# A change to a kernel

A Trainium2 kernel in raw Bass. Each change is traced through the code before it is run; then its result is given, and at the end why.

## The inputs

From the reference program:

~~~python
D_MODEL = 1024
BATCH = 1
SEQ = 256
DEPTH = 1
CONV_DIM = 512
CONV_WIDTH = 31
GLA_HEADS = 4
GLA_DK = 128
GLA_DV = 256
GLA_LOWRANK = 16
GLA_TAU = 16.0
GLA_CHUNK = 64
QK_DIM = GLA_HEADS * GLA_DK
V_DIM = GLA_HEADS * GLA_DV
N_BRANCH = 2
N_GROUPS = 4
EXPERTS_PER_GROUP = 8
N_EXPERTS = N_GROUPS * EXPERTS_PER_GROUP
TOP_K = 2
D_EXPERT = 512
EPS = 1e-6
N_MOD = 6
IN_SIZES = (2 * CONV_DIM, QK_DIM, QK_DIM, V_DIM, V_DIM, GLA_LOWRANK, N_BRANCH * D_MODEL)
IN_DIM = 2 * CONV_DIM + 2 * QK_DIM + 2 * V_DIM + GLA_LOWRANK + N_BRANCH * D_MODEL
ATTN_GROUPS = ((128, 1), (512, 4), (2048, 16))
N_ATTN_GROUPS = len(ATTN_GROUPS)
HEADS_PER_GROUP = 6
ATTN_HEADS = N_ATTN_GROUPS * HEADS_PER_GROUP
HEAD_DIM = 64
ATTN_WIDTH = ATTN_HEADS * HEAD_DIM
ATTN_OUT_WIDTH = HEADS_PER_GROUP * HEAD_DIM
REL_BUCKETS = 32
REL_MAX_DISTANCE = 2048
POOL_WINDOWS = (2, 4, 8, 16)
POOL_WIDTH = D_MODEL
POOL_GROUP = POOL_WIDTH // len(POOL_WINDOWS)
SSD_INNER = D_MODEL
SSD_HEAD_DIM = 64
def setup_inputs(seed=0):
    out = dict(first_inputs(seed))
    for name, value in second_inputs(seed + 1).items():
        if name != "x":
            out[name + "_2"] = value
    return out
def setup_inputs(seed=0):
    import zlib
    import numpy as np
    out = dict(_drawn_inputs(seed))
    spreads = {}
    factors = {'g_norm1': 3.339,
     'b_dw': 8.0,
     'g_conv_ln': 6.402,
     'b_conv_ln': 8.0,
     'b_conv_pw': 8.0,
     'b_a2': 8.0,
     'g_gla_norm': 6.684,
     'g_norm2': 2.878,
     'b_router_g': 8.0,
     'b_router_e': 8.0,
     'rel_bias_2': 7.733,
     'ln1_g_2': 3.582,
     'b_gate_2': 8.0,
     'ssd_conv_b_2': 4.74,
     'ssd_norm_w_2': 6.52,
     'ln2_g_2': 4.694,
     'ffn_conv_b_2': 4.837,
     'final_g_2': 25.873,
     'ssd_d_2': 49.206}
    for name, (base, spread) in spreads.items():
        noise = np.random.default_rng([zlib.crc32(name.encode()), seed]).standard_normal(out[name].shape)
        drawn = base * np.exp(spread * noise) if base else spread * noise
        out[name] = __import__('jax').numpy.asarray(drawn.astype(out[name].dtype))
    for name, factor in factors.items():
        out[name] = (out[name] * factor).astype(out[name].dtype)
    return out
~~~

## The kernel

This version passes the check below. Parts that the changes do not touch are left out, as marked.

~~~python
from contextlib import ExitStack
import concourse.bass as bass
from concourse import mybir
import numpy as np
F32 = mybir.dt.float32
F32R = mybir.dt.float32r
U32 = mybir.dt.uint32
ALU = mybir.AluOpType
ACT = mybir.ActivationFunctionType
AX = mybir.AxisListType.X
P = 128
S = 256
# ... lines 13 to 16 left out
SLOT = 2048
NU = 4
UNIT = 1024
WIDE = 4096
# ... lines 21 to 34 left out
    at, out = 0, {}
# ... lines 36 to 48 left out
        at, n = CONST_AT[name]
# ... lines 50 to 82 left out
        self.name, self.sem, self.at, self.count = name, None, {}, 0
    def up(self, label=None, by=1):
        self.count += by
        self.at[label] = self.count
# ... lines 87 to 105 left out
def build(nc, T, out, scratch):
    ctx = ExitStack()
    with ctx:
# ... lines 109 to 112 left out
        ARENA = 40870
        FINE = 12288
        arena = ctx.enter_context(nc.sbuf_tensor("arena", [P, ARENA], F32))
        with nc.sbuf_tensor("fine1", [P, FINE], F32R) as fine1:
            pass
        with nc.sbuf_tensor("above", [P, FINE], F32) as above:
            pass
        fine2 = ctx.enter_context(nc.sbuf_tensor("fine2", [P, FINE], F32R))
        idxb = ctx.enter_context(nc.sbuf_tensor("idxb", [P, 17], U32))
        banks = [ctx.enter_context(nc.psum_tensor(f"bank{i}", [P, 512], F32)) for i in range(8)]
        def shaped(v, *shape):
            names = "abcd"[:len(shape)]
            return v.rearrange(f"p ({' '.join(names)}) -> p {' '.join(names)}", **dict(zip(names, shape)))
        def flat(v):
            names = "abcd"[:len(v.shape) - 1]
            return v.rearrange(f"p {' '.join(names)} -> p ({' '.join(names)})")
        top = [0]
        def buf(n, *shape, at=None):
            if at is None:
                at = top[0]
                top[0] += n
            assert at + n <= ARENA, (at, n)
            v = arena[:, at:at + n]
            return shaped(v, *shape) if shape else v
        def repeat(v, n):
            return v.rearrange("p (o m) -> p o m", o=1).to_broadcast([P, n, v.shape[1]])
        def spread(v, n):
            return v.rearrange("p (m o) -> p m o", o=1).to_broadcast([P, v.shape[1], n])
        ring = [buf(SLOT) for _ in range(NS)]
        xbase = top[0]
        xT = buf(2048, 2, 1024)
        consts = buf(NCONST0)
        cols = buf(NCOLS)
        def col(name, i=0, n=1):
            at = COL_AT[name][0] + i
            return cols[:, at:at + n]
        h = buf(2048, 8, 256)
        u = buf(2048, 8, 256)
        mod = buf(64)
        am = buf(24)
        rstd = buf(256)
        rstd_of = buf(2)
        perm = buf(16, 2, 8)
        aacc_at = top[0]
        aacc = buf(1024, 2, 512)
        base = top[0]
        sq = shaped(flat(xT), 8, 256)
        consts1_at = top[0]
        consts1 = buf(NCONST1)
        cacc = buf(1024, 4, 256)
        sig = buf(1024, 4, 256)
        q_at = top[0]
        q = buf(1024, 4, 256)
        kk = buf(1024, 4, 256)
        v = buf(2048, 2, 1024)
        r = u
        gates = buf(4096, 16, 256)
        cz = buf(8 * 37, 8, 37)
        early_at = ARENA - 3 * WIDE
        assert top[0] <= early_at
        St = buf(3072, 3, 4, 256, at=early_at)
        qb = buf(1024, 4, 256, at=early_at + 3072)
        top[0] = early_at + WIDE
        scr = buf(5120)
        zp = buf(4 * 286, 4, 286)
        bcs = buf(1024, 4, 256)
        tmpm = buf(512)
        small = buf(64)
        attn = buf(1024, 2, 4, 128, at=xbase)
        kdT = buf(1024, 2, 4, 128, at=xbase + 1024)
        a1 = tmpm[:, 0:256]
        oh = shaped(flat(u)[:, 0:1152], 3, 384)
        rep = shaped(scr[:, 0:1152], 3, 384)
        lgT = shaped(scr[:, 2048:3072], 2, 512)
        lx = shaped(scr[:, 3072:4096], 2, 512)
        *es, eb, qe, ke = (scr[:, 1024 * i:1024 * i + 1024] for i in range(5))
        qf, kf, bf = flat(q), flat(kk), flat(bcs)
        dec = small[:, 0:16]
        dec3 = shaped(dec, 4, 4)
        ss = small[:, 16:24]
        rs = small[:, 24:32]
        on = shaped(scr[:, 1024:3072], 2, 1024)
        junk = tmpm[:, 256:512]
        mu = tmpm[:, 0:256]
# ... lines 197 to 203 stand in the diff
            return consts[:, at:at + n] if at < NCONST0 else consts1[:, at - NCONST0:at - NCONST0 + n]
        ident, ones, u128, before = (const(n) for n in ("ident", "ones", "u128", "before"))
        invcnt = shaped(const("invcnt"), 4, 256)
        iota = const("iota")
        down4 = const("down4")
        sel = const("sel")
        eps = col("eps")
        u64 = const("u64")
        masks = shaped(const("masks"), 7, 128).bitcast(U32)
        rtab, wa2 = col("rtab", 0, 18), col("w_a2", 0, 512)
        wr = shaped(col("w_r", 0, 288), 8, 36)
        wa1 = shaped(col("w_a1", 0, 128), 8, 16)
        wdt = shaped(col("w_dt", 0, 128), 8, 16)
        top[0] = base
        lgc = buf(256)
        rt = shaped(buf(256), 2, P)
        gm, wg, mx, oh4, t4, ex, sel8, m8, oi, o1, o2, om, ws, tmp = (rt[:, :, a:a + n] for a, n in (
            (0, 1), (1, 1), (2, 1), (4, 4), (8, 4), (12, 4), (16, 8), (24, 8), (32, 2), (40, 8), (48, 8), (56, 8), (64, 8), (72, 32)))
        comb = buf(64, 2, 32)
        mask = buf(64, 2, 32)
        rank = buf(64, 2, 32)
# ... lines 225 to 246 stand in the diff
        merged = u
        dtx = buf(32)
        dtt = buf(192)
        dx, dl, da, dcs, dd = (dtt[:, 32 * i:32 * i + 32] for i in range(5))
        an = dtt[:, 160:176]
        gate_b = [buf(2048, 8, 256) for _ in range(2)]
        zs = buf(2048, 8, 256)
        p0 = buf(8 * 264, 8, 264)
        base2 = top[0]
        q2 = buf(2304, 9, 256)
        k2 = buf(2304, 9, 256)
        vT = buf(2304, 2, 1152)
        toep = buf(18 * 256, 18, 256)
        scs = [buf(768) for _ in range(2)]
        pTs = [buf(768) for _ in range(2)]
        ya = buf(768, 2, 384)
        yaF = q2[:, 0:3, :]
        sm = buf(64)
        lsum = sm[:, 16:28]
        toep4 = toep.rearrange("p (g h) n -> p g h n", g=3)
        top[0] = base2
        over = top[0]
        top[0] = over + 768
        p1, p2 = (buf(8 * 264, 8, 264) for _ in range(2))
        pd = buf(2048, 8, 256)
        py = shaped(flat(p0)[:, 0:2048], 8, 256)
        xb = buf(12 * 259, 12, 259)
        xc = buf(3072, 12, 256)
        top[0] = over
        xT2 = buf(2048, 2, 1024)
        xd = buf(1024)
        BT = buf(256)
        S0 = buf(1024)
        ys = shaped(flat(xb)[:, 0:2048], 8, 256)
        cbm = buf(256, 2, 128)
        Lbs = [buf(512) for _ in range(2)]
        Cds = [buf(512) for _ in range(2)]
        assert top[0] <= over + 768 + 2 * 2112 + 2048
        top[0] = base2
        hidF = buf(22 * 256, 22, 256)
        NP_ = 4
        pads = [buf(2 * 258, 2, 258) for _ in range(NP_)]
        cv = [buf(512, 2, 256) for _ in range(NP_)]
        hT = buf(2048, 2, 1024)
        final_row = buf(1024)
        last_ss = buf(3)
        pieces, at_piece, loads, load_at = [], {}, [], {}
        def add_load(name, src, kt, n):
            slot = len(loads) % NS
            load_at[name] = len(loads)
            loads.append((shaped(ring[slot][:, 0:kt * n], kt, n), src))
            return loads[-1][0]
        def columns(w, c0, n):
            return w[:, c0:c0 + n].rearrange("(t p) n -> p t n", p=P)
        def add_pieces(name, w, c0, n, some=None):
            for i in some or range((n + 255) // 256):
                width = min(256, n - 256 * i)
                p = Piece(len(pieces), name, i, width)
                p.slot = add_load((name, i), columns(w, c0 + 256 * i, width), KT, width)
                at_piece[name, i] = p.n
                pieces.append(p)
        w_in, w_in2 = T["w_in"][0], T["w_in_2"][0]
        add_pieces("q", w_in, IN1["q"], 512)
        for name, n in (("k", 512), ("gt", 512), ("a", 512), ("r", 1024), ("v", 1024), ("gates", 2048)):
            add_pieces(name, w_in, IN1[name], n)
        w_pw = [add_load(("pw", i), columns(T["w_conv_pw"][0], 512 * i, 512), 4, 512) for i in range(2)]
        add_pieces("gla_o", T["w_gla_o"][0], 0, 1024)
        add_pieces("w_out", T["w_out"][0], 0, 1024)
        LOADS1, PIECES1 = len(loads), len(pieces)
        add_pieces("q2", w_in2, IN2["q"], 1152)
        add_pieces("k2", w_in2, IN2["k"], 1152)
        add_pieces("v2", w_in2, IN2["v"], 1024)
        w_v8 = add_load("v8", columns(w_in2, IN2["v"] + 1024, 128), KT, 128)
        add_pieces("pool", w_in2, IN2["pool"], 1024)
        add_pieces("z", w_in2, IN2["z"], 1024)
        add_pieces("gate0", w_in2, IN2["gates"], 1024)
        add_pieces("xbc", w_in2, IN2["xbc"], 1536)
        add_pieces("gate1", w_in2, IN2["gates"] + 1024, 1024, (0,))
        w_a = [add_load(("w_a", i), columns(T["w_a_2"][0], 512 * i, 512), 3, 512) for i in range(2)]
        w_pool = add_load("pool_w", T["pool_w_2"][0].rearrange("g (t p) n -> p (g t) n", p=P), 8, 256)
        add_pieces("gate1", w_in2, IN2["gates"] + 1024, 1024, (1, 2, 3))
        add_pieces("gate2", w_in2, IN2["gates"] + 2048, 1024)
        add_pieces("w_b", T["w_b_2"][0], 0, 1024)
        add_pieces("w_c", T["w_c_2"][0], 0, 1024)
        add_pieces("w_o", T["w_o_2"][0], 0, 1024)
        add_pieces("up", T["ffn_w_up_2"][0], 0, 5632)
        NPIECES = len(pieces)
        down = T["ffn_w_down_2"][0]
        w_down = [add_load(("down", i), down[256 * i:256 * i + 256, :].rearrange("(t p) n -> p t n", p=P), 2, 1024)
                  for i in range(11)]
        fines = (fine1, fine2)
        x_hi = [shaped(f[:, 0:2048], 8, 256) for f in fines]
        x_lo = [shaped(f[:, 2048:4096], 8, 256) for f in fines]
        w_parts = [[[f[:, 4096 + UNIT * (2 * i + j):4096 + UNIT * (2 * i + j) + UNIT] for j in range(2)] for i in range(NU)]
                   for f in fines]
        FACTOR = dict(q="u1", k="u1", gt="u1", a="u1", r="u1", v="u1", gates="u1", gla_o="og", w_out="merged1",
                      q2="u2", k2="u2", v2="u2", pool="u2", z="u2", gate0="u2", xbc="u2", gate1="u2", gate2="u2",
                      w_b="py", w_c="ys", w_o="merged2", up="u3")
        FIRST = dict(u1="q", og="gla_o", merged1="w_out", u2="q2", py="w_b", ys="w_c", merged2="w_o", u3="up")
        BEFORE = dict(og=("gates", 7), merged1=("gla_o", 3), py=("gate2", 3), ys=("w_b", 3), merged2=("w_c", 3), u3=("w_o", 3))
# ... lines 347 to 358 stand in the diff
            n = 12 * quad + i
            return n % NW, wides[n % NW].rearrange("p (e t n) -> p e t n", e=2, t=4 if i < 8 else 2), n
        def general_of(e0, i):
            n = 96 + 3 * e0 + i
            kt, cs = ((8, 512), (8, 512), (4, 1024))[i]
            at = GENERAL[n % NG]
            return at, shaped(wides[at], kt, cs), n
        x_in, consts_in, cols_in, consts1_in, oh_in = (signal(n) for n in ("x_in", "consts_in", "cols_in", "consts1_in", "oh_in"))
        consts_late, cols_late = signal("consts_late"), signal("cols_late")
        row_out, rep_out, toep_in, final_in = (signal(n) for n in ("bias_row_out", "bias_rows_out", "toep_in", "final_row_in"))
        out_written = [signal(f"out_written{i}") for i in range(4)]
        ada_in = [signal(f"ada_in{i}") for i in range(9)]
        ring_in = [signal(f"ring_in{i}") for i in range(NS)]
        wide_in = [signal(f"wide_in{i}") for i in range(NW)]
        general_in = [signal(f"general_in{i}") for i in range(NW)]
        h_in, ada_row_v, normed, scaled_v, x_lo_v, w_lo_v, out_v = (signal(n) for n in (
            "h_in", "ada_rows_by_vector", "normed", "scaled_by_vector", "x_lo", "w_lo_by_vector", "pieces_out_by_vector"))
        mod_out, logit, cum, decay_v, masked, states_out, conv, lnorm_v, o_norm, og_out = (signal(n) for n in (
            "mod_out", "decay_logits", "cumulated", "decay_by_vector", "masked", "states_out", "conv_taps",
            "layer_norm_by_vector", "o_normed", "o_gated"))
        route, gathered, hid_v, expert_v, general_v, moe_h = (signal(n) for n in (
            "routed", "gathered", "hidden_by_vector", "experts_by_vector", "general_by_vector", "moe_added"))
        dtx_v, biased, soft_v, pT_out, ya_v, dt_v, yaF_out, pooled, conv2_v, ssd_v, ssd_l, ssd_y, ssd_n, ffn_v, down_v, last_v = (
            signal(n) for n in (
                "dt_in", "scores_biased", "maxima", "weights_turned_out", "attention_out", "dt_by_vector", "attention_turned_out",
                "pooled", "conv2_by_vector", "ssd_in_by_vector", "ssd_decay_by_vector", "ssd_out", "ssd_normed", "ffn_conv",
                "down_x_lo_by_vector", "ends_by_vector"))
        cact_on, ada_row_a, sq_a, rstd_a, scaled_a, x_hi_a, w_hi_a, out_a = (signal(n) for n in (
            "cact", "ada_rows_by_scalar", "squared_by_scalar", "rms", "scaled_by_scalar", "x_hi", "w_hi", "pieces_out_by_scalar"))
        rep_on, softplus, decay_a, kd_out, lnorm_a, o_sq, o_norm_a, act_on = (signal(n) for n in (
            "bias_rows", "softplus", "decay_by_scalar", "kd_turned_out", "layer_norm_by_scalar", "o_squared", "o_normed_by_scalar", "activated"))
        uT_out, route_a, silu_a, send_out, hidT_out, expert_a, general_a = (signal(n) for n in (
            "u_turned_out", "routed_by_scalar", "silu_of_experts", "send_turned_out", "hidden_turned_out", "experts_by_scalar",
            "general_by_scalar"))
        gate_sig, exps, dt_a, py_out, xc_on, ssd_a, ssd_e, ssd_q, ffn_a, down_hi, last_a = (signal(n) for n in (
            "gates_on", "weights", "dt_by_scalar", "py_out", "xc_on", "ssd_in_by_scalar", "ssd_decay_by_scalar", "ssd_squared",
            "ffn_silu", "down_x_hi", "ends_by_scalar"))
        fills = signal("fills")
        x_turned, norm_sum, ada_sum, ada_mod, rep_made, products_of, small_made, scores, kd_turned, states, ln_sum, o_made, on_turned, conv_out = (
            signal(n) for n in ("x_turned", "norm_sum", "ada_sum", "ada_mod", "bias_rows_made", "products", "decay_in", "scores", "kd_turned",
                                "states", "layer_norm_sum", "o_made", "o_turned", "conv_out"))
        router, u_turned, gather, up_made, send_turned, hid_turned, down_made, sent, general_t = (signal(n) for n in (
            "router", "u_turned", "gather", "expert_up", "send_turned", "hidden_turned", "expert_down", "sent", "general_products"))
        late, scores2, p_turned, weighed, ya_turned, branch_out, ssd_t, ssd_y_made, down_done, h_turned = (signal(n) for n in (
            "late_columns", "scores2", "weights_turned", "weighed", "attention_turned", "branch_out", "ssd_products", "ssd_y_made",
            "down_products", "h_turned"))
        branch_v = signal("gated_branch")
        squares, perm_out, perm_in = signal("squares_added"), signal("gain_out"), signal("gain_in")
        held = {}
        def bank_of(done, label):
            return banks[held.get((done.name, label), 0)]
        def lo_done(n, half):
            return w_lo_v[n, half]
        def out_of(name):
            return out_v if name in ON_VECTOR else out_a
        def ada_slot(f):
            if f < 8:
                return f, ada_slots[f], None
            if f < 20:
                return (f - 8) % 3, ada_slots[(f - 8) % 3], f - 3 if f >= 11 else f - 8
            if f < 24:
                return (8, 2)[f % 2], ada_slots[(8, 2)[f % 2]], {20: None, 21: 19}.get(f, f - 2)
            return (f - 24) % 3, ada_slots2[(f - 24) % 3], f - 3 if f >= 27 else None
        ADA = (range(0, 4), range(4, 10), range(10, 16))
        def ada_group(j):
            return [g for g in range(3) if j in ADA[g]][0]
        def ada_row(g):
            return ada_row_v if g < 2 else ada_row_a
        def ada_source(f):
            w, c0 = (T["w_ada"][0], 512 * (f // 2)) if f < 24 else (T["w_ada_f"], 512 * (f // 2 - 12))
            return w[512 * (f % 2):512 * (f % 2) + 512, c0:c0 + 512].rearrange("(t p) n -> p t n", p=P)
        LEVEL_PIECES = (3, 3, 2, 2, 2, 2, 2)
        LEVEL_TAPS = (4, 5, 5, 5, 5, 4, 3)
        STATES_AT = 5
        SSD_PIECES = (1, 1, 1, 1, 1, 0, 0, 0)
        heads = [(ic, hh) for ic in range(2) for hh in range(6)]
        ssd_jobs = [(tc, g, hq) for tc in range(2) for g in range(2) for hq in range(2)]
        rows = 18 * 384
        def tensor_program(e):
# ... lines 438 to 450 left out
            def make_first(p, half, bank):
# ... lines 452 to 462 left out
                if half:
                    for kt in range(KT):
                        e.wait_ge(*x_lo_v[name, "tile", kt])
# ... lines 466 to 468 left out
            def make(half_at):
# ... lines 470 to 481 left out
                if first:
                    e.wait_ge(*x_lo_v[FACTOR[p.name], half])
# ... lines 484 to 496 left out
            def advance(name, n):
                for _ in range(n):
                    assert pieces[state["split"] // 2].name == name, (pieces[state["split"] // 2].name, name)
# ... lines 500 to 529 left out
            def norm(i, squares=sq):
# ... lines 531 to 535 left out
                ins.then_inc(*norm_sum.up(i))
# ... lines 537 to 658 left out
            e.wait_ge(*conv["taps"])
# ... lines 660 to 669 left out
            for tc in range(2):
                for g in range(2):
                    bank = misc(og_out, (tc, g))
# ... lines 673 to 678 left out
            e.wait_ge(*act_on["conv"])
# ... lines 680 to 712 left out
            e.matmul(bank[:, 0:256], ones, sq[:, 6, :], start=False, stop=True).then_inc(*norm_sum.up(1))
# ... lines 714 to 737 left out
            e.matmul(bank[:, 0:64], before, flat(mask), start=True, stop=False, skip_group_check=True)
            e.matmul(bank[:, 32:64], ones, mask[:, 0, :], start=False, stop=True, skip_group_check=True).then_inc(*router.up("ranks"))
            def gather_tokens(quad, gs=(0, 1)):
                for g in gs:
                    bank = take(2 + g, gathered, (quad, g))
                    for j in range(4):
                        k = 4 * g + j
                        for tc in range(2):
                            ins = e.matmul(bank[:, j * P:j * P + P], uT[:, tc, k * P:k * P + P],
# ... lines 747 to 753 left out
            for quad in range(8):
# ... lines 755 to 793 left out
                ob = [take(2 + n, (expert_a, expert_v)[n], ("ye", quad)) for n in range(2)]
                e.wait_ge(*hidT_out[quad])
                if quad == 7:
                    for k in range(4):
                        s, _, n = wide_of(quad, 8 + k)
                        slot = shaped(wides[s], 4, 1024)
# ... lines 800 to 819 left out
                for m in range(8):
                    if quad == 0 and m % 2 == 0:
                        take(4 + m // 2, moe_h, m + 1)
                    if m == 0:
                        e.wait_ge(*expert_a["ye", quad])
                    if m == 4:
                        e.wait_ge(*expert_v["ye", quad])
                    if quad == m == 0:
                        e.wait_ge(*mod_out[2])
                    ins = e.matmul(banks[4 + m // 2][:, (m % 2) * 256:(m % 2) * 256 + 256], ye[:, i, m * P:m * P + P],
# ... lines 830 to 833 left out
            with e.If_ne(reg, 0):
# ... lines 835 to 839 left out
                for e0 in range(0, NE, 2):
                    bank = banks[1 + e0 // 2 % 3]
                    if e0 >= 6:
                        e.wait_ge(*general_v["combB", e0 - 6])
# ... lines 844 to 846 left out
                    ins.then_inc(*general_t.up(("combB", e0)))
                e.wait_ge(*general_v["combB", NE - 2])
# ... lines 849 to 1100 left out
        def vector_program(e):
# ... lines 1102 to 1127 left out
            def move_out(p):
# ... lines 1129 to 1135 left out
                elif p.name == "gla_o":
# ... lines 1137 to 1143 left out
                elif p.name == "w_out":
# ... lines 1145 to 1149 left out
                elif p.name == "k2":
# ... lines 1151 to 1153 left out
                elif p.name == "w_b":
# ... lines 1155 to 1157 left out
                elif p.name == "w_c":
# ... lines 1159 to 1161 left out
                elif p.name == "w_o":
# ... lines 1163 to 1165 left out
                elif p.name == "up":
# ... lines 1167 to 1189 left out
            def low_half():
# ... lines 1191 to 1194 left out
                tt(lo, flat(p.slot[:, 4 * half:4 * half + 4, :]), hi.bitcast(F32), ALU.subtract).then_inc(*w_lo_v.up((p.n, half)))
                state["split"] += 1
                flush(NU - 1)
            def advance(name, n):
                for _ in range(2 * n):
                    assert pieces[state["split"] // 2].name == name, (pieces[state["split"] // 2].name, name)
# ... lines 1201 to 1205 left out
            def x_low(name, src, g):
# ... lines 1207 to 1209 left out
                tt(x_lo[ph][:, at, :], src[:, at, :], x_hi[ph][:, at, :].bitcast(F32), ALU.subtract).then_inc(*x_lo_v.up((name, g)))
# ... lines 1211 to 1229 left out
            def norm_split(i, name, g_col):
                ph = int(at_piece[FIRST[name], 0] >= PIECES1)
                for k in range(KT):
# ... lines 1233 to 1235 left out
                    ins.then_inc(*x_lo_v.up((name, "tile", k)))
# ... lines 1237 to 1250 left out
            def rest(k):
                e.wait_ge(*scaled_v[0, k])
                e.wait_ge(*x_hi_a["u1", "tile", k])
                tt(x_lo[0][:, k, :], u[:, k, :], x_hi[0][:, k, :].bitcast(F32), ALU.subtract).then_inc(*x_lo_v.up(("u1", "tile", k)))
# ... lines 1255 to 1305 left out
            def factors(li):
# ... lines 1307 to 1309 left out
                late, early = (slice(m, 2 * m), slice(0, m)) if li else (slice(0, 2 * m), slice(0, 2 * m))
# ... lines 1311 to 1316 left out
                tt(ko[:, :, early], kt[:, :, early], et[:, :, early], ALU.mult).then_inc(*decay_v.up(("k", li)))
            def conv_taps():
                e.wait_ge(*out_v["a", 1])
                e.wait_ge(*fills["zp"])
                for m in range(4):
                    ts(cacc[:, m, :], zp[:, m, 0:256], col("w_dw", m * 31), ALU.mult, col("b_dw", m), ALU.add).then_inc(
                        *conv.up((m, 0)))
                yield
                for j in range(1, 31):
                    for m in range(4):
                        e.wait_ge(*conv[m, j - 1])
                        stt(cacc[:, m, :], zp[:, m, j:j + 256], col("w_dw", m * 31 + j), cacc[:, m, :], ALU.mult, ALU.add).then_inc(
                            *conv.up((m, j) if j < 30 or m < 3 else "taps"))
# ... lines 1330 to 1333 left out
            for li in range(7):
# ... lines 1335 to 1355 left out
                if li == STATES_AT:
# ... lines 1357 to 1360 left out
                    tt(flat(qb), qf, eb, ALU.mult).then_inc(*decay_v.up("qb"))
# ... lines 1362 to 1404 left out
            for tc in range(2):
                for g in range(2):
                    e.wait_ge(*on_turned[tc, g])
                    e.wait_ge(*act_on["r", g])
                    for j in range(4):
                        m = 4 * g + j
                        ins = stt(r[:, m, tc * P:tc * P + P], bank_of(og_out, (tc, g))[:, j * P:j * P + P], col("g_gla_norm", m),
                                  r[:, m, tc * P:tc * P + P], ALU.mult, ALU.mult)
                    ins.then_inc(*og_out.up((tc, g)))
            e.wait_ge(*act_on["gates", 1])
            for m0 in range(0, 8, 2):
# ... lines 1416 to 1423 left out
                elif m0 < 6:
                    x_low("og", r, m0 // 2 - 1)
            e.wait_ge(*act_on["gates", 3])
# ... lines 1427 to 1514 left out
            for quad in range(8):
# ... lines 1516 to 1539 left out
                e.tensor_copy(ye[:, i, 512:1024], banks[3][:, :]).then_inc(*expert_v.up(("ye", quad)))
            with e.If_ne(reg, 0):
# ... lines 1542 to 1549 left out
                for e0 in range(0, NE, 2):
                    e.wait_ge(*general_t["combB", e0])
                    e.tensor_copy(combB[:, e0:e0 + 2, :], shaped(banks[1 + e0 // 2 % 3][:, :], 2, 256)).then_inc(
                        *general_v.up(("combB", e0)))
                e.wait_ge(*general_v["combB", NE - 2])
                for x in range(NE):
                    hb = x % 2
                    for g in range(2):
# ... lines 1558 to 1565 left out
                        tt(hv, hv, combB[:, x:x + 1, :].to_broadcast([P, 2, 256]), ALU.mult).then_inc(*general_v.up(("hid", x, g)))
# ... lines 1567 to 1765 left out
            e.wait_ge(*act_on["z", 1])
# ... lines 1767 to 1834 left out
        def scalar_program(e):
# ... lines 1836 to 1838 left out
            def move_out(p):
# ... lines 1840 to 1843 left out
                for j, ps in enumerate(one):
# ... lines 1845 to 1847 left out
                    elif p.name == "k":
                        ins = act(kk[:, m, :], ps, ACT.Copy)
                    elif p.name == "gt":
                        ins = act(sig[:, m, :], ps, ACT.Sigmoid)
                    elif p.name == "r":
                        ins = act(r[:, m, :], ps, ACT.Copy)
                    elif p.name == "gates":
                        ins = act(gates[:, m, :], ps, ACT.Copy)
                    elif p.name == "q2":
                        ins = act(q2[:, m, :], ps, ACT.Copy, scale=0.125)
                    elif p.name == "pool":
                        ins = act(p0[:, m, 8:264], ps, ACT.Copy)
                    elif p.name == "z":
                        ins = act(zs[:, m, :], ps, ACT.Copy)
                    elif p.name in ("gate0", "gate1", "gate2"):
                        i = int(p.name[4])
                        ins = act(gate_b[i % 2][:, m, :], ps, ACT.Identity, bias=col("b_gate_2", 8 * i + m))
                    elif p.name == "xbc":
# ... lines 1866 to 1868 left out
                elif p.name == "v2":
                    ins = act(vT[:, :, c:c + 256], both, ACT.Copy)
                elif p.name == "up":
# ... lines 1872 to 1885 left out
            def high_half():
# ... lines 1887 to 1892 left out
                elif at >= 2 * PIECES1:
                    e.wait_ge(*sent[7])
                hi = w_parts[int(p.n >= PIECES1)][at % NU][0][:, 0:4 * p.width]
                act(hi, flat(p.slot[:, 4 * half:4 * half + 4, :]), ACT.Copy).then_inc(*w_hi_a.up((p.n, half)))
                state["split"] += 1
                flush(NU - 1)
            def advance(name, n):
                for _ in range(2 * n):
                    assert pieces[state["split"] // 2].name == name, (pieces[state["split"] // 2].name, name)
# ... lines 1902 to 1917 left out
            def root(i):
                e.wait_ge(*norm_sum[i])
# ... lines 1920 to 2023 left out
            ins.then_inc(*act_on.up("conv"))
            e.wait_ge(*out_a["r", 3])
            for g in range(2):
                act(r[:, 4 * g:4 * g + 4, :], r[:, 4 * g:4 * g + 4, :], ACT.Silu).then_inc(*act_on.up(("r", g)))
            flush()
            e.wait_ge(*out_a["gates", 7])
            for g in range(4):
                act(gates[:, 4 * g:4 * g + 4, :], gates[:, 4 * g:4 * g + 4, :], ACT.Sigmoid).then_inc(*act_on.up(("gates", g)))
            advance("gla_o", 1)
            for g in range(2):
                e.wait_ge(*og_out[1, g])
                x_high("og", r, g)
# ... lines 2036 to 2050 left out
            for tc in range(2):
                for g in range(2):
                    e.wait_ge(*u_turned[tc, g])
                    act(shaped(uT[:, tc, :], 8, P)[:, :, 64 * g:64 * g + 64],
# ... lines 2055 to 2062 left out
            for quad in range(8):
# ... lines 2064 to 2079 left out
                act(ye[:, i, 0:512], banks[2][:, :], ACT.Copy).then_inc(*expert_a.up(("ye", quad)))
# ... lines 2081 to 2152 left out
            for g in range(2):
                act(zs[:, 4 * g:4 * g + 4, :], zs[:, 4 * g:4 * g + 4, :], ACT.Silu).then_inc(*act_on.up(("z", g)))
# ... lines 2155 to 2197 left out
            for g in range(2):
                e.wait_ge(*ssd_n["y", g])
                x_high("ys", ys, g)
            advance("w_c", 3)
            flush()
            advance("w_o", 1)
            for g in range(2):
                e.wait_ge(*out_v["w_c", 2 * g + 1])
                x_high("merged2", merged, g)
            advance("w_o", 3)
            flush()
            advance("up", 1)
            norm_rows(4, lambda pair: out_v["w_o", pair])
            norm_split(4, "u3", lambda k: col("ln2_g_2", k))
            advance("up", 5)
            for tc in range(2):
                for g in range(2):
                    e.wait_ge(*h_turned[tc, g])
                    act(hT[:, tc, 512 * g:512 * g + 512], bank_of(last_a, ("h", tc, g))[:, :], ACT.Copy).then_inc(
                        *last_a.up(("h", tc, g)))
            advance("up", 16)
            def down_high(n):
                if n % 2 == 0:
                    e.wait_ge(*ring_in[load_at["down", n // 2] % NS]["down", n // 2])
                if n < NU:
                    e.wait_ge(*products_of[NPIECES - (NU - n + 1) // 2, n % 2])
                else:
                    e.wait_ge(*down_done[n - NU])
                act(w_parts[1][(2 * NPIECES + n) % NU][0], w_down[n // 2][:, n % 2, :], ACT.Copy).then_inc(*down_hi.up(("w", n)))
            def down_x_high(i):
                at = 2 * (i % 4)
                if i < 4:
                    e.wait_ge(*products_of[NPIECES - 1, i // 2])
                else:
                    e.wait_ge(*down_done[2 * (i - 4) + 1])
                e.wait_ge(*ffn_v["hid", 11 + i])
                act(x_hi[1][:, at:at + 2, :], hidF[:, 2 * i:2 * i + 2, :], ACT.Copy).then_inc(*down_hi.up(("x", i)))
            down_high(0)
            flush(1)
            down_high(1)
            down_x_high(0)
            flush()
            for i in range(11):
                if i:
                    down_x_high(i)
                    down_high(2 * i)
                    down_high(2 * i + 1)
            act(last_ss[:, 2:3], eps, ACT.Sqrt)
            for tc in range(2):
                e.wait_ge(*last_v["y", tc, 1])
                e.activation(xT[:, tc, :], hT[:, tc, :], ACT.Square, bias=0.0, scale=1.0,
                             accum_out=last_ss[:, tc:tc + 1]).then_inc(*last_a.up(("sq", tc)))
                e.wait_ge(*last_a["sq", tc])
                act(last_ss[:, tc:tc + 1], last_ss[:, tc:tc + 1], ACT.Sqrt, bias=eps, scale=1.0 / D).then_inc(
                    *last_a.up(("rms", tc)))
        def gpsimd_program(e):
            e.memset(cz[:, :, :], 0.0).then_inc(*fills.up("cz"))
            e.memset(a1[0:17, :], 1.0).then_inc(*fills.up("a1"))
            e.memset(zp[:, :, 0:30], 0.0).then_inc(*fills.up("zp"))
            e.wait_ge(*row_out[0])
            e.wait_ge(*scores[2, 1])
            e.dma_start(bass.AP(scratch.tensor, 0, [[rows, P], [1, rows]]),
                        bass.AP(scratch.tensor, P * rows, [[0, P], [1, rows]])).then_inc(*rep_out.up(0, 16))
            e.wait_ge(*moe_h[7])
            e.memset(p0[:, :, 0:8], 0.0).then_inc(*fills.up("p0"))
            e.wait_ge(*yaF_out[1])
            e.memset(p1[:, :, 0:8], 0.0)
            e.memset(p2[:, :, 0:8], 0.0).then_inc(*fills.up("p12"))
            e.memset(xb[:, :, 0:3], 0.0).then_inc(*fills.up("xb"))
            e.wait_ge(*out_v["w_c", 3])
            for i in range(NP_):
                e.memset(pads[i][:, :, 0:2], 0.0).then_inc(*fills.up(("ffn", i)))
        def sync_program(e):
            def ada(j):
                for f in (2 * j, 2 * j + 1):
# ... lines 2273 to 2280 stand in the diff
            def load(name, n=1):
                for i in range(n):
                    label = (name, first[name]) if name in first else name
                    at = load_at[label]
                    prior = at - NS
                    if prior >= 0 and not LOADS1 <= at < LOADS1 + NS:
                        kind = names[prior]
                        if kind in at_piece:
                            e.wait_ge(*lo_done(at_piece[kind], 1))
                        elif kind[0] == "down":
                            e.wait_ge(*down_v["w", 2 * kind[1] + 1])
                        else:
                            e.wait_ge(*fp32_done(kind))
                    elif prior >= 0:
                        e.wait_ge(*sent[7])
                    slot, src = loads[at]
                    e.dma_start(slot, src).then_inc(*ring_in[at % NS].up(label, 16))
                    if name in first:
                        first[name] += 1
            names = list(load_at)
            first = {n[0]: 0 for n in names if isinstance(n, tuple)}
            def fp32_done(kind):
                if kind == "v8":
                    return late["v8"]
                if kind == "pool_w":
                    return branch_out["pool", 3]
                if kind[0] == "pw":
                    return conv_out[4 * kind[1] + 2]
                return branch_out["w_a", 4 * kind[1] + 2]
            def expert(quad, i):
                s, slot, n = wide_of(quad, i)
                if n >= NW:
                    prior, pi = (n - NW) // 12, (n - NW) % 12
                    e.wait_ge(*(up_made[prior, pi | 1] if pi < 8 else down_made[prior, pi - 8 | 1]))
                elif n < len(early):
                    e.wait_ge(*on_turned[1, 1])
                    if n == 1:
# ... lines 2318 to 2327 stand in the diff
                    return
                src, at, kt = (w1v, 4 * (i // 2), 4) if i < 4 else (w3v, 4 * (i // 2) - 8, 4) if i < 8 else (w2v, 2 * (i // 2) - 8, 2)
                for x in range(2):
                    e.dma_start(slot[:, x, :, :], src[quad, :, 2 * (i % 2) + x, at:at + kt, :]).then_inc(*wide_in[s].up(n, 16))
            e.dma_start(xT, T["x"].rearrange("o (t p) d -> p (o t) d", p=P)).then_inc(*x_in.up(0, 16))
            e.dma_start(consts[:, 0:CONSTS_FIRST], T["consts"][:, 0:CONSTS_FIRST]).then_inc(*consts_in.up("first", 16))
            e.dma_start(cols[:, 0:COLS_FIRST], T["cols"][:, 0:COLS_FIRST]).then_inc(*cols_in.up("first", 16))
            for j in range(4):
                ada(j)
                if j == 1:
                    e.dma_start(flat(oh)[0:33, :], T["consts"][0:33, NCONST0 + NCONST1:NCONST]).then_inc(*oh_in.up(0, 16))
            load("q", 2)
            load("k", 1)
            e.dma_start(cols[:, COLS_FIRST:NCOLS], T["cols"][:, COLS_FIRST:NCOLS]).then_inc(*cols_late.up(0, 16))
            e.dma_start(consts1, T["consts"][:, NCONST0:NCONST0 + NCONST1]).then_inc(*consts1_in.up(0, 16))
            load("k", 1)
            ada(4)
            e.dma_start(consts[:, CONSTS_FIRST:NCONST0], T["consts"][:, CONSTS_FIRST:NCONST0]).then_inc(*consts_late.up(0, 16))
            load("gt", 1)
            ada(5)
            load("gt", 1)
            ada(6)
            load("a", 2)
            ada(7)
            load("r", 3)
            ada(8)
            load("r", 1)
            load("v", 2)
            ada(9)
            load("v", 2)
            load("gates", 2)
            ada(10)
            load("gates", 2)
            ada(11)
            load("gates", 4)
            ada(12)
            load("pw", 2)
            load("gla_o", 1)
            expert(0, 0)
            load("gla_o", 1)
            expert(0, 1)
            ada(13)
            load("gla_o", 1)
            expert(0, 2)
# ... lines 2372 to 2377 stand in the diff
                if quad == 4:
                    e.wait_ge(*route["flag"])
                    reg = e.alloc_register()
                    e.reg_load(reg, idxb[0:1, 16:17])
                for i in range(0 if quad else len(early), 12):
                    expert(quad, i)
            with e.If_ne(reg, 0):
                e.wait_ge(*sent[7])
                for x in range(NE):
                    for i, name in enumerate(("w1", "w3", "w2")):
                        s, slot, n = general_of(x, i)
                        if n - 96 >= NG:
                            px, pi = (n - NG - 96) // 3, (n - NG - 96) % 3
                            e.wait_ge(*(general_t["up", px, 1, pi] if pi < 2 else general_t["down", px]))
                        e.dma_start(slot, T[name][0, x].rearrange("(t p) n -> p t n", p=P)).then_inc(*general_in[s].up(n, 16))
                for s in GENERAL:
                    e.wait_ge(*general_in[s].now())
                e.wait_ge(*general_t["down", NE - 1])
                e.wait_ge(*general_a["silu", NE - 1, 1])
            load("q2", 5)
            e.wait_ge(*rep_out[0])
            e.wait_ge(*sent[7])
            e.dma_start(toep, bass.AP(scratch.tensor, 127, [[rows - 1, P], [384, 18], [1, 256]])).then_inc(*toep_in.up(0, 16))
            load("k2", 5)
            load("v2", 4)
            load("v8")
            load("pool", 4)
            load("z", 4)
            load("gate0", 4)
            load("xbc", 6)
            load("gate1", 1)
            load("w_a", 2)
            load("pool_w")
            load("gate1", 3)
            load("gate2", 4)
            load("w_b", 4)
            load("w_c", 4)
            load("w_o", 4)
            e.wait_ge(*out_v["w_c", 3])
            e.dma_start(final_row, T["final_row"]).then_inc(*final_in.up(0, 16))
            load("up", 22)
            load("down", 11)
            for tc in range(2):
                for g in range(2):
                    e.wait_ge(*last_v["out", tc, g])
                    e.dma_start(out[0, tc * P:tc * P + P, 512 * g:512 * g + 512], xT[:, tc, 512 * g:512 * g + 512]).then_inc(
                        *out_written[2 * tc + g].up(0, 16))
            for s in range(4):
                e.wait_ge(*out_written[s][0])
        for program in (tensor_program, vector_program, scalar_program, gpsimd_program, sync_program):
            program(Blank())
        for s in signals:
            s.sem, s.count = ctx.enter_context(nc.semaphore(s.name)), 0
        block = ctx.enter_context(nc.Block())
        block.sync(sync_program)
        block.gpsimd(gpsimd_program)
        block.scalar(scalar_program)
        block.vector(vector_program)
        block.tensor(tensor_program)
DIRECT = ["x", "w_ada", "w_in", "w_conv_pw", "w_gla_o", "w_out", "w1", "w3", "w2", "w_ada_f", "w_in_2", "w_a_2", "pool_w_2", "w_b_2", "w_c_2", "w_o_2",
          "ffn_w_up_2", "ffn_w_down_2"]
def lay_columns(inputs):
    def fcol(v):
        return v.reshape(-1, P).T
    def taps(v):
        return v.reshape(v.shape[0], -1, P).transpose(2, 1, 0).reshape(P, -1)
    def pad(v):
        return np.concatenate([v, np.zeros((P - v.shape[0], v.shape[1]), np.float32)])
    def tiles(v):
        return v.reshape(-1, P, v.shape[1]).transpose(1, 0, 2).reshape(P, -1)
    def rows(v):
        return np.broadcast_to(v.reshape(1, -1), (P, v.size))
    a = {k: np.asarray(v) for k, v in inputs.items()}
    parts = {
        "w_dw": taps(a["w_dw"][0]), "ssd_conv_w_2": taps(a["ssd_conv_w_2"][0]),
        "ffn_conv_w_2": taps(a["ffn_conv_w_2"][0]),
# ... lines 2454 to 2464 left out
    for name, n in COLS:
        v = parts[name] if name in parts else fcol(a[name])
        assert v.shape == (P, n), (name, v.shape)
        out.append(v)
    return np.ascontiguousarray(np.concatenate(out, 1).astype(np.float32, copy=False))
# ... lines 2470 to 2486 left out
~~~

## The check

Each version is built for the chip and then run in the instruction-level simulator with its race detector on. The run must end, and the outputs must be finite and agree with the reference within bounds. A version can fail by a data race, a semaphore race, a deadlock, NaN or inf, wrong values, a read of memory that it has not written, or a refusal by the build. The simulator fills memory that was never written with NaN and refuses most reads of bytes that still belong to an earlier tile. The race detector takes semaphore waits and drains, with what follows from them, as order. Queue order serves between TensorE's matmuls and transposes, except in the row-tile case below; on another engine it does not order a compute instruction's write after an earlier compute instruction's read, whatever the distance. It also counts as data races, when nothing orders them, two engines on one PSUM bank and 32-partition quadrant, reads included; two matmuls from different row tiles of one tiling mode into one bank and quadrant; and two Pool instructions in which different Q7 cores both read or both write the same 16 partitions, the cores being counted from each operand's start partition. A wait on an engine's compute instruction covers its earlier compute instructions. Most reads of SBUF or PSUM bytes last written under another tensor's name are refused, padding included.

## Change 1, to the kernel above

~~~diff
--- before.py
+++ after.py
@@ -197,7 +197,7 @@
         ada_slots = [flat(gates)[:, 0:SLOT], flat(gates)[:, SLOT:2 * SLOT], flat(St)[:, 0:SLOT], arena[:, q_at:q_at + SLOT],
                      flat(v), scr[:, 0:SLOT], scr[:, SLOT:2 * SLOT], arena[:, q_at - SLOT:q_at],
                      arena[:, early_at + SLOT:early_at + 2 * SLOT]]
-        ada_slots2 = [arena[:, q_at:q_at + SLOT], flat(v), arena[:, consts1_at:consts1_at + SLOT]]
+        ada_slots2 = [arena[:, xbase:xbase + SLOT], arena[:, consts1_at:consts1_at + SLOT], flat(u)]
         assert NCONST1 + 1024 >= SLOT
         def const(name):
             at, n = CONST_AT[name]
@@ -225,22 +225,24 @@
         slotn = buf(64, 2, 32)
         combO = buf(64, 2, 32)
         cnt = buf(2)
-        uT_at = top[0]
-        uT = buf(2048, 2, 1024)
+        uT_at = 2 * SLOT
+        uT = buf(2048, 2, 1024, at=uT_at)
         hot = buf(2 * 32 * CAP, 2, 32, CAP)
         hot2 = hot.rearrange("p t e c -> p t (e c)")
+        assert top[0] <= q_at
+        top[0] = q_at + WIDE
         sendw = buf(512, 2, 2, 128)
         sendT = buf(512, 2, 256)
         xg = buf(2048, 2, 8, 128)
         s1 = buf(512)
         hid = buf(512)
         hidT = buf(1024, 2, 4, 128, at=aacc_at)
-        ye = buf(2048, 2, 1024)
+        ye = buf(2048, 2, 1024, at=xbase)
         moe_end = top[0]
         assert moe_end <= early_at
         combT = buf(256, at=xbase + 1024)
-        combB = buf(8192, 32, 256, at=uT_at + 2048)
-        assert uT_at + 2048 + 8192 <= moe_end
+        combB = buf(8192, 32, 256, at=q_at)
+        assert q_at + 8192 <= moe_end
         hidG = buf(2048, 2, 4, 256, at=uT_at)
         sG = buf(1024, 2, 512, at=xbase)
         top[0] = base
@@ -347,12 +349,10 @@
         ROWS = ("v", "v2")
         TILE_BY_TILE = ("u1", "u2", "u3")
         ON_VECTOR = ("a", "gla_o", "w_out", "k2", "w_b", "w_c", "w_o")
-        early = [arena[:, at:at + WIDE] for at in (early_at + WIDE, early_at + 2 * WIDE, early_at)]
-        wides = early + [arena[:, 0:WIDE]] + [above[:, WIDE * i:WIDE * i + WIDE] for i in range(FINE // WIDE)] + [
-            arena[:, WIDE:2 * WIDE]]
-        assert 2 * WIDE == xbase + 2048
+        early = [arena[:, at:at + WIDE] for at in (early_at + WIDE, early_at + 2 * WIDE, early_at, q_at)]
+        wides = early + [arena[:, 0:WIDE]] + [above[:, WIDE * i:WIDE * i + WIDE] for i in range(FINE // WIDE)]
         NW = len(wides)
-        GENERAL = list(range(NW - 1))
+        GENERAL = [i for i in range(NW) if i != 3]
         NG = len(GENERAL)
         w1v, w3v, w2v = (T[n][0].rearrange("(j e) (p t) n -> j p e t n", e=4, p=P) for n in ("w1", "w3", "w2"))
         def wide_of(quad, i):
@@ -2273,8 +2273,10 @@
                     s, mem, prior = ada_slot(f)
                     if prior is not None:
                         e.wait_ge(*ada_sum[prior])
+                    elif f == 25:
+                        e.wait_ge(*act_on["conv"])
                     elif f == 26:
-                        e.wait_ge(*act_on["conv"])
+                        e.wait_ge(*x_lo_v["og", 1])
                     elif f >= 24:
                         e.wait_ge(*o_made[1, 1])
                     e.dma_start(shaped(mem, 4, 512), ada_source(f)).then_inc(*ada_in[s].up(f, 16))
@@ -2318,10 +2320,8 @@
                         e.wait_ge(*lnorm_v["scaled"])
                 elif n == len(early):
                     e.wait_ge(*w_lo_v[PIECES1 - 1, 1])
-                elif n < NW - 1:
+                else:
                     e.wait_ge(*products_of[PIECES1 - 1, 1])
-                else:
-                    e.wait_ge(*norm_sum[1])
                 if quad == 7 and i >= 8:
                     for x in range(4):
                         e.dma_start(shaped(wides[s], 4, 1024)[:, x, :], w2v[quad, :, x, i - 8, :]).then_inc(*wide_in[s].up(n, 16))
@@ -2372,6 +2372,7 @@
             load("gla_o", 1)
             ada(14)
             load("w_out", 2)
+            expert(0, 3)
             ada(15)
             load("w_out", 2)
             for quad in range(8):
~~~

### Trace

**Step 1. Hunks in order.**
- `ada_slots2` becomes `xbase` (xT, 2048), `consts1_at` (2048) and `flat(u)`. Before it was `q_at`, `flat(v)` and consts1.
- `uT_at = 2 * SLOT`. `hot` moves down behind the small router buffers, `top[0] = q_at + WIDE`, `ye` goes to `xbase`, and `combB` to `q_at`.
- `early` gains a fourth slot at `q_at`; `wides` loses `arena[:, WIDE:2 * WIDE]`; `GENERAL` drops index 3.
- `ada`: f=25 waits `act_on["conv"]`, f=26 waits `x_lo_v["og", 1]`.
- `expert`: the `norm_sum[1]` wait goes, and every n above `len(early)` and below `NW` waits `products_of[PIECES1 - 1, 1]`.
- `expert(0, 3)` is issued before `ada(15)`.

**Step 2. Sizes.** The removed assert `2 * WIDE == xbase + 2048` gives xbase = 6144, so NS = 3: ring at 0..6144, xT at 6144..8192. `uT` is 4096..6144, exactly ring slot 2.
From `base`: lgc 256, rt 256, five 64-word buffers, cnt 2, making 834. `hot` is 64·CAP; four experts sharing 128 columns suggest CAP = 32, so 2048, total 2882. `q_at - base` is NCONST1 + cacc 1024 + sig 1024, and `assert NCONST1 + 1024 >= SLOT` makes that at least 3072. The new `assert top[0] <= q_at` holds.
Then sendw 512 + sendT 512 + xg 2048 + s1 512 + hid 512 = 4096, so `moe_end = q_at + 8192`. `assert q_at + 8192 <= moe_end` holds with equality. Since q, kk, v and gates alone end at q_at + 8192 before `early_at`, the other assert holds too.

**Step 3. Wide slots.** NW is still 4 + 1 + 3 = 8. n=0..3 use early slots, n=4 is arena[0:4096], n=5..7 are `above`, and n=8 reuses slot 0 after `up_made[0, 1]`. Quad 0 resumes at `len(early)` = 4, so `expert(0, 3)` is neither skipped nor doubled. Middle trip: n=43 is quad 3, i=7, slot 3, prior n=35 = (2, 11), waiting `down_made[2, 3]`. Last: n=95 is slot 7, prior 87 = (7, 3), waiting `up_made[7, 3]`. Each wait names the reader of the old contents.

**Step 4. Does `expert(0, 3)` hit live q, kk, v?** It waits `on_turned[1, 1]`. That transposes the normalised o, which depends on o_made, hence on scores, states and v. Vector's q and k decay reads feed those scores, so they are covered. No later ada tile sits at `q_at`: `ada_slots[3]` and `[4]` carry only f=3 and f=4. Router buffers stop below `q_at` and resume at `q_at + WIDE`. The bytes are free.

**Step 5. n=4 and n=5.** arena[0:4096] is ring slots 0 and 1. Loads of part one number 34; index 33 lands in slot 0, 31 in slot 1. `w_lo_v[PIECES1 - 1, 1]` covers both, and each low half follows its high half. `above` waits for the last product of part one, which is the last reader of the fine words. The removed `norm_sum[1]` wait protected only xT from the old eighth slot, and that slot is gone.

**Step 6. `uT` in ring slot 2.** The last load there is index 32, w_out piece 2. Its high and low halves are complete before the tensor engine multiplies it. `uT` is copied out after `u_turned`, later in the TensorE queue. The Trainium skill says matmuls start and complete in program order, so that signal covers the products. The first part-two load into slot 2 is index 35, in `LOADS1 <= at < LOADS1 + NS`, which waits `sent[7]`; the last gather precedes it. On the general path `hidG` sits there, and sync waits `general_t["down", NE - 1]` before `load("q2", 5)`.

**Step 7. `ye` at `xbase`.** It aliases `sq`. The copies follow quad 0's down products, queued after `norm_sum[1]`. Among the later uses, `combT` and `sG` belong to the general branch; `sG` follows its up products and so `sent[7]`. The writer of `combT` is in omitted lines. `combB` is copied after `general_t["combB", e0]`, behind all sends; its range covers wide 3, which `GENERAL` avoids, and xg, s1 and hid, all consumed by then.

**Step 8. f=24 at `xbase`.** It waits `o_made[1, 1]`. attn and kdT live there; attn feeds o directly and kdT feeds states, which feed o. No printed reader remains.

**Step 9. f=25 at consts1.** Region: consts1 and cacc. The old f=26 used the same bytes with the same `act_on["conv"]` wait, but came after `expert(0, 0)` and its `on_turned` wait. Could something in consts1 be read between? `u64` and `masks` (1024 together) serve the cumulative sums and the levels, before o_made; f=24 already waited for that. `ident` and `ones` are used much earlier and later, so they belong in the permanent part; `CONST_AT` is omitted.

Deadlock question: sync stops in `ada(12)` before `load("pw", 2)`. Scalar reaches `act_on.up("conv")` before `advance("gla_o", 1)`, and the taps and layer norm need neither pw nor gla_o. The gates loads are already issued. The remaining condition is that TensorE does not wait for f=25 before its layer-norm sums; those placements are in omitted lines.

**Step 10. f=26 at `flat(u)`.** r is u. `x_low("og", r, m0 // 2 - 1)` at m0=4 is group 1, after vector's og products and after `x_high`. That covers both readers of r.
Does it need a load that sync has not issued? pw and gla_o 0 and 1 precede `ada(13)`, and scalar asks only for `advance("gla_o", 1)` before `x_high("og", r, g)`. Thus the wait can be met, unless TensorE consumes ada 13 before conv_out, in unseen lines. Whether merged1 is stored in u is also in omitted lines (1137 to 1143).

**Step 11. Late ada tiles.** f=27 and 30 return to `xbase`, 28 and 31 to consts1, 29 to u, each after `ada_sum[f - 3]`. f=30 shares bytes with `sq`, whose first squares follow `out_v["w_out", 0]`. If TensorE sums f=30 before that piece's products, the chain orders it; otherwise nothing printed orders the squares. Likewise f=31 must precede the router's lgc, and f=29 the rewrite of u. The deciding order lies in lines 680 to 712. Sync issues `ada(15)` between w_out loads, which run up to three pieces ahead of use, so an earlier sum is possible but not shown.

**Step 12. Weighing.** Sizes, asserts, slot reuse and the general path close on printed lines. No certain fault appears. The open risks are a race of f=30 with `sq`, then a cycle through the waits of f=25 and f=26. The riskiest new access is the f=26 load into u, closed for r by `e.wait_ge(*x_lo_v["og", 1])`. The forecast is a pass, with a data race the likeliest alternative.

Verdict before the run: it passes the check (chance of passing: 70 in 100).

### Result

The version passed the check. It also gave the right result on a Trainium2 chip.

## Why change 1 passed

A near version failed with a data race:

~~~text
RaceCondition: Single-core race (core 0)
WRITE(arena) without proper synchronization with prior op READ(arena) which is DVE instruction #302, but this WRITE is only synchronized with DVE instructions through #295. The current op is SDMA packets on HWDGE queue of SP (qSPDynamicHW) engines 0,1,2,3,4,5,6,7,8,9,10,11,12,13,14,15 (#65 on engine 0).
Prior Instruction I-2975 : DVE TensorTensor wait:S[x_hi]>=9 out=[dt.float32r@fine1_set+2048:[[12288, 128], [1, 1024]]] in=[dt.float32@arena_set+13514:[[40870, 128], [1, 1024]], dt.float32@fine1_set:[[12288, 128], [1, 1024]]] op=AluOpType.subtract  update:S[x_lo]++1
[cut]
~~~

From that version to this one:

~~~diff
--- before.py
+++ after.py
@@ -2277,5 +2277,5 @@
                         e.wait_ge(*act_on["conv"])
                     elif f == 26:
-                        e.wait_ge(*og_out[1, 1])
+                        e.wait_ge(*x_lo_v["og", 1])
                     elif f >= 24:
                         e.wait_ge(*o_made[1, 1])
~~~

The easiest break is the move of f=26 to `flat(u)`. Because `r = u`, that DMA overwrites the bytes vector and scalar still read to split "og".

The near version waited on `og_out[1, 1]`, raised by the gated product that writes r. `x_low("og", r, ...)` is queued later on vector and reads r afterwards. Its message shows this: DVE #302 is a subtract from arena+13514 with `x_hi` at fine1+0, into fine1+2048, 1024 elements. That is `x_low` for group 0. The writer is an SP queue DMA ordered only through #295; the message does not name it, but the wait of f=26 is the sole differing line and its destination, `flat(u)`, holds the r that #302 reads.

Here the wait is `x_lo_v["og", 1]`, raised by the group 1 subtract, queued after #302. By the check's statement, a wait on an engine's compute instruction covers its earlier compute instructions, so both low-half reads are ordered. The scalar reads are ordered through `x_low`: #302 waits `x_hi`>=9, eight u1 tiles plus group 0; group 1 likely waits 10, its lines being left out. The wait can be met, since `ada(13)` follows the first two `gla_o` loads and scalar needs only `advance("gla_o", 1)` first.

The deciding rule follows from the check: before a DMA overwrites a buffer, its last compute reader on each engine, not only its last writer, must be ordered by semaphore waits and drains or what follows from them.

The trace in hindsight. Step 10 decided it: group 1's `x_low` is the last printed read of r, queued after the group 0 read on which the near version races. Step 12 overstates: "Sizes, asserts, slot reuse and the general path close on printed lines". CAP is not printed and step 2 inferred 32; step 7 itself leaves the writer of `combT` to omitted lines. The other counts hold: 834 + 2048 = 2882, 4096 + 4096 = 8192, 34 loads, and n=43 and n=95 as stated. Step 9 also guesses the width of `u64` and where `ident` and `ones` lie. Steps 9, 10 and 11 left open f=25, f=26 and f=29 to f=31 against unseen lines; the simulator pass settles those orders and deadlocks for the checker, and the chip gave the right result.

To carry over. When a DMA destination moves onto an aliased buffer, list every later reader under each alias, and check that the wait covers the last reader rather than only the last writer; then check that the issuing queue has already sent what that reader needs.
